# A change to a kernel

A Trainium2 kernel in raw Bass. Each change is traced through the code before it is run; then its result is given, and at the end why.

## The inputs

From the reference program:

~~~python
D_MODEL = 1024
BATCH = 1
SEQ = 512
DEPTH = 1
CHUNK = 64
N_ATTN_HEADS = 8
HEAD_DIM = 64
ATTN_WIDTH = N_ATTN_HEADS * HEAD_DIM
CONV_GROUPS = 8
CONV_WIDTH_CH = 512
CONV_K = 3
Q_BLOCK = 128
FFN_HIDDEN = int(math.ceil(8 * D_MODEL / 3 / 256) * 256)
RMS_EPS = 1e-6
_COLS = [ATTN_WIDTH, ATTN_WIDTH, ATTN_WIDTH, N_ATTN_HEADS,
         CONV_WIDTH_CH, CONV_WIDTH_CH, CONV_WIDTH_CH,
         D_MODEL, D_MODEL]
IN_COLS = sum(_COLS)
_SPLITS = list(np.cumsum(_COLS)[:-1])
N_MIXERS = 2
EXPAND = 2
BRANCH = EXPAND * D_MODEL
EPS = 1e-6
DA_HEAD = 64
DA_HEADS = BRANCH // (2 * DA_HEAD)
DA_VDIM = 2 * DA_HEAD
S5_GROUP = 16
S5_GROUPS = BRANCH // S5_GROUP
S5_STATE = 64
S5_CHUNK = 128
DT_MIN = 1e-3
DT_MAX = 1e-1
_drawn_inputs = setup_inputs
def setup_inputs(seed=0):
    out = dict(first_inputs(seed))
    for name, value in second_inputs(seed + 1).items():
        if name != "x":
            out[name + "_2"] = value
    return out
def setup_inputs(seed=0):
    import zlib
    import numpy as np
    out = dict(_drawn_inputs(seed))
    spreads = {}
    factors = {'l0_norm_g_2': 5.251,
     'l0_q_norm_g_2': 8.0,
     'l0_k_norm_g_2': 8.0,
     'l0_lam_q1_2': 8.0,
     'l0_lam_k1_2': 8.0,
     'l0_lam_q2_2': 38.344,
     'l0_lam_k2_2': 30.376,
     'l0_head_norm_g_2': 25.613}
    for name, (base, spread) in spreads.items():
        noise = np.random.default_rng([zlib.crc32(name.encode()), seed]).standard_normal(out[name].shape)
        drawn = base * np.exp(spread * noise) if base else spread * noise
        out[name] = __import__('jax').numpy.asarray(drawn.astype(out[name].dtype))
    for name, factor in factors.items():
        out[name] = (out[name] * factor).astype(out[name].dtype)
    return out
~~~

## The kernel

This version passes the check below. Parts that the changes do not touch are left out, as marked.

~~~python
from contextlib import ExitStack
import concourse.bass as bass
from concourse import mybir
F32 = mybir.dt.float32
F32R = mybir.dt.float32r
ACT = mybir.ActivationFunctionType
ALU = mybir.AluOpType
AX_X = mybir.AxisListType.X
P = 128
S = 512
D = 1024
TB = S // P
KD = D // P
FF = 2816
KF = FF // P
E2 = 2048
EPS = 1e-6
MASKED = -1e37
H1 = 8
H2 = 16
LAM0 = 0.2
QSEG = [0, 128, 384, 768]
KSEG = [0, 512, 896, 1152]
CAUSAL = 1280
C_Q, C_K, C_V, C_F, C_GB, C_GC, C_HC, C_SC, C_SA = 0, 512, 1024, 1536, 1544, 2056, 2568, 3080, 4104
class Queues:
    ENGINES = ("pe", "act", "dve", "pool", "sp")
    def __init__(self, nc, ctx):
        self.nc, self.ctx = nc, ctx
        self.prog = {e: [] for e in self.ENGINES}
        self.sems, self.count, self.reached = {}, {}, {}
    def _sem(self, name):
        if name not in self.sems:
            self.sems[name] = self.ctx.enter_context(self.nc.semaphore(name))
            self.count[name] = 0
        return self.sems[name]
    def wait(self, eng, *marks):
        for m in marks:
            if m is None:
                continue
            if isinstance(m, list):
                self.wait(eng, *m)
                continue
            name, value = m
            if self.reached.get((eng, name), 0) >= value:
                continue
            self.reached[(eng, name)] = value
            sem = self.sems[name]
            self.prog[eng].append(lambda e, sem=sem, value=value: e.wait_ge(sem, value))
    def do(self, eng, name, fn, *marks):
        self.wait(eng, *marks)
        if name is None:
            self.prog[eng].append(fn)
            return None
        name = f"{eng}_{name}"
        sem = self._sem(name)
        self.count[name] += 1
        self.prog[eng].append(lambda e: fn(e).then_inc(sem, 1))
        return name, self.count[name]
    def dma(self, eng, name, out, in_, *marks, **how):
        self.wait(eng, *marks)
        name = f"dma_{name}"
        sem = self._sem(name)
        self.count[name] += 16
        self.prog[eng].append(lambda e: e.dma_start(out, in_, **how).then_inc(sem, 16))
        return name, self.count[name]
class Bank:
    def __init__(self, t):
        self.t, self.free = t, []
def row_bc(ap, n):
    return ap.rearrange("(a d) -> a d", a=1).to_broadcast([P, n])
def build(nc, A, out, x1_d, x2_d, ot_d):
    with ExitStack() as ctx:
        q = Queues(nc, ctx)
        def sbuf(stack, name, shape, dt=F32):
            return stack.enter_context(nc.sbuf_tensor(name, shape, dt))
        banks = [Bank(ctx.enter_context(nc.psum_tensor(f"ps{i}", [P, 512], F32))) for i in range(8)]
        PJ, SB, TBK = banks[0:4], banks[4:6], banks[6:8]
        ident = sbuf(ctx, "ident", [P, P])
        tab = sbuf(ctx, "tab", [P, S])
        gqk = sbuf(ctx, "gqk", [P, 512])
        lam = sbuf(ctx, "lam", [P, 8])
        gh = sbuf(ctx, "gh", [P, 2])
        raw = [sbuf(ctx, f"raw{i}", [P, 2048]) for i in range(3)]
        whi = [sbuf(ctx, f"whi{i}", [P, 2048], F32R) for i in range(2)]
        wlo = [sbuf(ctx, f"wlo{i}", [P, 2048], F32R) for i in range(2)]
        hth = sbuf(ctx, "hth", [P, KD, S], F32R)
        htl = sbuf(ctx, "htl", [P, KD, S], F32R)
        st = sbuf(ctx, "st", [P, 64])
        neghalf = sbuf(ctx, "neghalf", [P, 8])
        c_mem = [q.do("pool", "const", lambda e: e.memset(neghalf[:], -0.5)),
# ... lines 92 to 100 left out
        halves = []
        def half(nk, ncols, parts, dst=None, after=None):
            halves.append(dict(nk=nk, nc=ncols, parts=parts, dst=dst, after=after, lo={}, done=None, split=0,
                               steps=0, pre=[len(halves) + 1], eng="dve"))
            return len(halves) - 1
        def kview(w, k0, nk, c0, ncols):
            return w.rearrange("(k p) n -> p k n", p=P)[:, k0:k0 + nk, c0:c0 + ncols]
        state = dict(dma=0)
        def load(n):
            while state["dma"] <= min(n, len(halves) - 1):
                i = state["dma"]
                h = halves[i]
                if i >= 3 and halves[i - 3]["split"] < halves[i - 3]["nk"]:
                    break
                before = halves[i - 3]["read"] if i >= 3 else None
                rv = raw[i % 3][:, 0:h["nk"] * h["nc"]].rearrange("p (k n) -> p k n", n=h["nc"])
                for c, nk, k0, src in h["parts"]:
                    h["in"] = q.dma("sp", f"raw{i % 3}", rv[:, k0:k0 + nk, c:c + src.shape[2]], src, before,
                                    h["after"]() if h["after"] else None)
                state["dma"] += 1
# ... lines 121 to 149 left out
        owners = []
        def mms(bank, triples, first, last, waits=()):
            q.wait("pe", *waits)
            if first:
                q.wait("pe", bank.free)
            mark = None
            for i, (o, l, r, w) in enumerate(triples):
                fin = i == len(triples) - 1
                mark = q.do("pe", "mm" if fin else None, lambda e, o=o, l=l, r=r, a=(first and i == 0), z=(last and fin):
                            e.matmul(o, l, r, start=a, stop=z), w)
            return mark
        def unit(n, total, bank, kts, c0, nat, xh, xl, kx, first, last, tok=slice(0, S), ready=None, per=2):
            h = halves[n]
            load(n + 3)
            q.wait("pe", ready)
            mark = None
            for i0 in range(0, len(kts), per):
# ... lines 167 to 191 left out
        HTH, HTL = (lambda k: hth[:, k, :]), (lambda k: htl[:, k, :])
        ht_ready = [None]
        def rsqrt_mean(n, src, dst, width, *marks):
            a = q.do("dve", "var", lambda e: e.tensor_scalar(dst, src, 1.0 / width, EPS, ALU.mult, ALU.add), *marks)
            return q.do("pool", "pow", lambda e: e.tensor_tensor(dst, dst, neghalf[:, 0:n], ALU.pow), a, c_mem)
        def square_sum(src, junk, acc, *marks):
            m = q.do("act", "sq", lambda e: e.activation(junk, src, ACT.Square, accum_out=acc), *marks, junked[0])
            junked[0] = m
            return m
        junked = [None]
        def hi_lo(name, src, hi, lo, *marks, scale=1.0):
            a = q.do("act", name, lambda e: e.activation(hi, src, ACT.Copy, scale=scale), *marks)
            if isinstance(scale, float) and scale == 1.0:
                return q.do("dve", name, lambda e: e.tensor_tensor(lo, src, hi.bitcast(F32), ALU.subtract), a, *marks)
            return q.do("dve", name, lambda e: e.scalar_tensor_tensor(lo, src, scale, hi.bitcast(F32), ALU.mult,
                                                                      ALU.subtract), a, *marks)
        def transpose_ht(tb, xn, xn_mark, b0, b1):
            for i, b in enumerate((b0, b1)):
                q.wait("pe", xn_mark, c_ident, b.free)
                for k in range(4):
                    kk = 4 * i + k
# ... lines 213 to 219 left out
            return tr, z
        def finish(gen):
            while True:
                try:
                    next(gen)
                except StopIteration as e:
                    return e.value
        def advance(gen, n):
            for _ in range(n):
                next(gen, None)
        def merge(a, na, b, nb):
            live, due = True, 0
            for _ in a:
                due += nb
                while live and due >= na:
                    due -= na
                    live = next(b, b) is not b
            finish(b)
# ... lines 238 to 242 left out
            def x_load(tb):
                xm[tb] = q.dma("act", f"xr{tb}", xs[tb], x_src[tb], xs_free[tb](), x_src_mark)
# ... lines 245 to 292 left out
        def both(stack, name, shape):
            with ExitStack() as c:
                plain = sbuf(c, f"{name}_f", shape)
            return plain, sbuf(stack, name, shape, F32R)
# ... lines 297 to 305 left out
        ptl_f, ptl = both(mix, "ptl", [P, CAUSAL])
# ... lines 307 to 318 left out
        wfr = sbuf(mix, "wfr", [P, 64])
        wfh = sbuf(mix, "wfh", [P, 64], F32R)
        wfl = sbuf(mix, "wfl", [P, 64], F32R)
        tab0 = sbuf(mix, "tab0", [P, S])
        zt = sbuf(mix, "zt", [P, S + 2])
        ucx = ExitStack()
        utri = sbuf(ucx, "utri", [P, S])
        ucx.close()
        cv = sbuf(mix, "cv", [P, S])
        def flat(t):
            return t.rearrange("p a b -> p (a b)")
# ... lines 330 to 369 left out
        def boundary_halves(n, dst_b, dst_d):
            halves[n - 1]["dst"], halves[n + 1]["dst"] = dst_b, dst_d
            halves[n - 3]["pre"] = [n - 2, n - 1]
            for i in range(n - 2, n):
                halves[i]["pre"] = [i + 2]
            halves[n]["pre"], halves[n + 1]["pre"] = [n + 2], []
            for i in range(n, n + 3):
                halves[i]["eng"] = "pool"
# ... lines 378 to 388 left out
        small = [q.dma("act", "small", wfr[:].rearrange("p (k n) -> p k n", n=H1), kview(w_in, 0, 8, C_F, H1)),
                 q.dma("act", "small", bfb[:], row_bc(A["b_f"][0], H1))]
        for j in range(3):
            small.append(q.dma("act", "small", cwt[:, :, j:j + 1].rearrange("p c a -> p (c a)"),
                               A["conv_w"][0][j].rearrange("(c p) -> p c", p=P),
                               allow_slow_non_contiguous=True))
        gains = pth_f[:, 0:384].rearrange("p (a d) -> p a d", d=64)
        for i, nme in enumerate(("l0_q_norm_g_2", "l0_k_norm_g_2", "l0_lam_q1_2", "l0_lam_k1_2", "l0_lam_q2_2",
                                 "l0_lam_k2_2")):
            q.dma("act", "small", gains[:, i, :], row_bc(A[nme], 64))
        small = q.dma("act", "small", gh[:, 0:1], A["l0_head_norm_g_2"].rearrange("(p a) -> p a", a=1))
        load(2)
        c_u = q.do("pool", "const", lambda e: e.memset(utri[:], 1.0))
        c_u = q.do("pool", "const", lambda e: e.affine_select(
            out=utri[:], in_=utri[:], compare_op=ALU.is_ge, fill=0.0, base=0, pattern=[[1, S]],
            channel_multiplier=-1), c_u)
        c_t0 = q.do("pool", "const", lambda e: e.memset(tab0[:], 0.0))
        c_t0 = q.do("pool", "const", lambda e: e.affine_select(
            out=tab0[:], in_=tab0[:], compare_op=ALU.is_ge, fill=MASKED, base=384, pattern=[[-1, S]],
            channel_multiplier=1), c_t0)
        ht_marks = []
        def start():
            xn = {}
            def normed(tb):
                s = square_sum(xs[tb], bt[1][:, 0:D], st[:, 8 * tb:8 * tb + 1], xin[tb], warm)
                rs = rsqrt_mean(1, st[:, 8 * tb:8 * tb + 1], st[:, 8 * tb + 1:8 * tb + 2], D, s)
                xn[tb] = q.do("dve", "xn", lambda e: e.scalar_tensor_tensor(
                    xs[tb], xs[tb], st[:, 8 * tb + 1:8 * tb + 2], gpre[:], ALU.mult, ALU.mult), rs, s, g_pre)
            def turned(tb):
                tr, z = transpose_ht(tb, xs[tb], xn[tb], SB[tb % 2], TBK[tb % 2])
                ht_marks.append(z)
                return tr
# ... lines 421 to 441 left out
        start()
        def proj_qk(which):
            dh, dl, sc = ((qh, ql, 0.125), (kh, kl, 1.0))[which]
            for half_i in range(2):
                n = 2 + 2 * which + half_i
                for j in range(4):
                    b = PJ[j]
                    mm = yield from unit(n, 16, b, range(4), P * j, False, HTH, HTL, 4 * half_i, half_i == 0,
                                         half_i == 1, ready=ht_marks)
                    if half_i == 1:
                        old = halves[3]["done"] if which else None
                        z = hi_lo("qk", b.t[:], dh[:, j, :], dl[:, j, :], mm, old, scale=sc)
                        b.free = [z]
                        qk_done[j] = z
                    yield
        finish(proj_qk(0))
        a = q.do("act", "wf", lambda e: e.activation(wfh[:], wfr[:], ACT.Copy), small)
        wf = q.do("dve", "wf", lambda e: e.tensor_tensor(wfl[:], wfr[:], wfh[:].bitcast(F32), ALU.subtract), a, small)
        i8 = q.do("act", "wf", lambda e: e.activation(id8[:], ident[0:H1, 0:H1], ACT.Copy), c_ident)
        fb, cb = TBK
        for tb in range(TB):
            tk = slice(P * tb, P * tb + P)
            o = fb.t[:, 8 * tb:8 * tb + 8]
            tr = []
            for k in range(KD):
                w = slice(8 * k, 8 * k + 8)
                tr += [(o, hth[:, k, tk], wfh[:, w], None), (o, htl[:, k, tk], wfh[:, w], None),
                       (o, hth[:, k, tk], wfl[:, w], None)]
            fm = mms(fb, tr, True, True, (ht_marks, wf))
        bfv = bfb[:].rearrange("p (a d) -> p a d", a=1).to_broadcast([P, TB, H1])
        t = q.do("dve", "f", lambda e: e.tensor_tensor(fx[:].rearrange("p (a d) -> p a d", a=TB),
                                                       fb.t[:, 0:32].rearrange("p (a d) -> p a d", a=TB), bfv,
                                                       ALU.add), fm, small)
        fb.free = [t]
        a = q.do("act", "f", lambda e: e.activation(fe[:], fx[:], ACT.Abs), t)
        a = q.do("act", "f", lambda e: e.activation(fe[:], fe[:], ACT.Exp, scale=-1.0), a)
        a = q.do("act", "f", lambda e: e.activation(fe[:], fe[:], ACT.Ln, bias=1.0), a)
        lf = q.do("dve", "f", lambda e: e.scalar_tensor_tensor(logf[:], fx[:], 0.0, fe[:], ALU.min, ALU.subtract), a, t)
        g8 = gqk[:].rearrange("p (a d) -> p a d", d=64)
        gv = lambda i: gains[:, i:i + 1, :].to_broadcast([P, 4, 64])
        q.do("dve", "lam", lambda e: e.tensor_scalar(g8[:, 0:4, :], gv(0), 0.125, None, ALU.mult), small)
        q.do("dve", "lam", lambda e: e.tensor_copy(g8[:, 4:8, :], gv(1)))
        gp = q.do("dve", "lam", lambda e: e.tensor_scalar(gh[:, 1:2], gh[:, 0:1], 0.5 * (1.0 - LAM0), None, ALU.mult))
        for i in range(2):
            t = q.do("dve", "lam", lambda e, i=i: e.tensor_tensor_reduce(
                out=ptl_f[:, 64 * i:64 * i + 64], in0=gains[:, 2 + 2 * i, :], in1=gains[:, 3 + 2 * i, :],
                scale=1.0, scalar=0.0, op0=ALU.mult, op1=ALU.add, accum_out=lam[:, i:i + 1]))
        a = q.do("act", "lam", lambda e: e.activation(lam[:, 2:4], lam[:, 0:2], ACT.Exp), t)
        t = q.do("dve", "lam", lambda e: e.tensor_tensor(lam[:, 4:5], lam[:, 3:4], lam[:, 2:3], ALU.subtract), a)
        lm = q.do("dve", "lam", lambda e: e.tensor_scalar(lam[:, 5:6], lam[:, 4:5], -LAM0, None, ALU.add), t)
        kproj = proj_qk(1)
        advance(kproj, 8)
        for tb in range(TB):
            ct = mms(cb, [(cb.t[0:H1, P * tb:S], logf[:, 8 * tb:8 * tb + 8], utri[:, 0:S - P * tb], None)],
                     tb == 0, tb == TB - 1, (lf, c_u))
        for qb in range(TB):
            cqm = mms(fb, [(fb.t[:, 8 * qb:8 * qb + 8], utri[:, P * (qb - tb):P * (qb - tb) + P],
                            logf[:, 8 * tb:8 * tb + 8], None) for tb in range(qb + 1)], True, True)
        ctm = hi_lo("ct", cb.t[0:H1, :], cth, ctl, ct, scale=-1.0)
        cb.free = [ctm]
        cqd = q.do("dve", "ct", lambda e: e.tensor_copy(cq[:], fb.t[:, 0:32]), cqm)
        fb.free = [cqd]
        finish(kproj)
        g1 = q.dma("act", "gpost", gpost[:], row_bc(A["norm_mix_post"][0], D), ht_marks)
        g2 = q.dma("act", "gpre", gpre[:], row_bc(A["norm_ffn_pre"][0], D), ht_marks)
        tbk = [0]
        def next_t():
            tbk[0] += 1
            return TBK[tbk[0] % 2]
        ya_done = []
        def proj_conv():
            n = n_cv
            pad = q.do("pool", "pad", lambda e: e.memset(zt[:, 0:2], 0.0))
            cvm = [pad, ct, cqm, halves[2]["done"]]
            for j in range(4):
                for half_i in range(2):
                    for i in range(3):
                        b = PJ[i]
                        mm = yield from unit(n, 12, b, range(4), P * i, False, HTH, HTL, 4 * half_i, half_i == 0,
                                             half_i == 1)
                        if half_i == 1:
                            if i == 0:
                                a = q.do("act", "gc", lambda e, b=b: e.activation(zt[:, 2:S + 2], b.t[:], ACT.Copy),
                                         mm, cvm)
                                b.free = [a]
                            elif i == 1:
                                z = q.do("dve", "z", lambda e, b=b: e.tensor_tensor(zt[:, 2:S + 2], b.t[:],
                                                                                    zt[:, 2:S + 2], ALU.mult), mm, a)
                                b.free = [z]
                                c = q.do("dve", "cv", lambda e, j=j: e.tensor_scalar(
                                    cv[:], zt[:, 0:S], cwt[:, j, 0:1], None, ALU.mult), z, pad, small, cvm)
                                for s in (1, 2):
                                    c = q.do("dve", "cv", lambda e, j=j, s=s: e.scalar_tensor_tensor(
                                        cv[:], zt[:, s:S + s], cwt[:, j, s:s + 1], cv[:], ALU.mult, ALU.add), c, z)
                            else:
                                c = q.do("dve", "cv", lambda e, b=b: e.tensor_tensor(cv[:], cv[:], b.t[:], ALU.mult),
                                         c, mm)
                                b.free = [c]
                                cvm = hi_lo("ya", cv[:], yah[:, j, :], yal[:, j, :], c, cvm)
                                ya_done.append(cvm)
                        yield
                    n += 1
        yb_done = []
        bt_used, sx_used, pt_used = [ht_marks, ht_marks], [ht_marks, ht_marks], [lm]
        def attn1():
            bias, pn, pt, sums, mq = {}, {}, {}, {}, {}
            def row_bias(h):
                s = h % 2
                b = next_t()
                l8 = id8[:, h:h + 1].to_broadcast([H1, P])
                bm = mms(b, [(b.t[:], l8, cth, None), (b.t[:], l8, ctl, None)], True, True, (ctm, i8))
                for qb in range(TB):
                    n = P * (qb + 1)
                    bias[h] = q.do("dve", "bias", lambda e, qb=qb, n=n: e.scalar_tensor_tensor(
                        bt[s][:, QSEG[qb]:QSEG[qb] + n], b.t[:, 0:n], cq[:, 8 * qb + h:8 * qb + h + 1],
                        tab0[:, 384 - P * qb:S], ALU.add, ALU.add), bm, cqd, c_t0, bt_used[s])
                b.free = [bias[h]]
            def scores(h, qb):
                j, r, s = h // 2, slice(64 * (h % 2), 64 * (h % 2) + 64), h % 2
                n = P * (qb + 1)
                b = SB[qb % 2]
                qs, o = slice(P * qb, n), b.t[:, 0:n]
                mm = mms(b, [(o, qh[r, j, qs], kh[r, j, 0:n], None), (o, qh[r, j, qs], kl[r, j, 0:n], None),
                             (o, ql[r, j, qs], kh[r, j, 0:n], None)], True, True, (qk_done[j],))
                mq[h] = mm
                sl = sx[s][:, QSEG[qb]:QSEG[qb] + n]
                c = 4 * s + qb
                t = q.do("dve", "max", lambda e: e.tensor_tensor_reduce(
                    out=sl, in0=o, in1=bt[s][:, QSEG[qb]:QSEG[qb] + n], scale=-1.0, scalar=3e38, op0=ALU.add,
                    op1=ALU.min, accum_out=nm[:, c:c + 1]), mm, bias[h], sx_used[s])
                b.free = [t]
                bt_used[s] = t
                sums[h, qb] = q.do("act", "exp", lambda e: e.activation(
                    sl, sl, ACT.Exp, bias=nm[:, c:c + 1], scale=-1.0, accum_out=ls[:, c:c + 1]), t)
            def divide(h, qb):
                s = h % 2
                c = 4 * s + qb
                sl = sx[s][:, QSEG[qb]:QSEG[qb] + P * (qb + 1)]
                rr = q.do("dve", "rl", lambda e: e.reciprocal(rl[:, c:c + 1], ls[:, c:c + 1]), sums[h, qb])
                pn[h, qb] = q.do("act", "pn", lambda e: e.activation(sl, sl, ACT.Copy, scale=rl[:, c:c + 1]), rr)
            def turn(h, kb):
                s = h % 2
                sx_used[s], pt[h, kb] = transposed(sx[s], lambda qb: pn[h, qb], kb, pth, ptl, pt_used[0])
            def times_v(h):
                j, r = h // 2, slice(64 * (h % 2), 64 * (h % 2) + 64)
                vc = slice(P * j, P * j + P)
                b = next_t()
                tr = []
                for kb in range(TB):
                    o = b.t[:, P * kb:S]
                    ks = slice(KSEG[kb], KSEG[kb] + S - P * kb)
                    tr += [(o, vh[:, kb, vc], pth[:, ks], pt[h, kb]), (o, vl[:, kb, vc], pth[:, ks], None),
                           (o, vh[:, kb, vc], ptl[:, ks], None)]
                mm = mms(b, tr, True, True, (v_done,))
                pt_used[0] = mm
                z = hi_lo("yb", b.t[r, :], qh[r, j, :], ql[r, j, :], mm, mq[h])
                b.free = [z]
                yb_done.append(z)
# ... lines 600 to 620 left out
                    times_v(h - 1)
                    yield
        def transposed(p, ready, kb, pth, ptl, pt_free):
            b = next_t()
            q.wait("pe", b.free)
            for qb in range(kb, TB):
                c = QSEG[qb] + P * kb
                tr = q.do("pe", "pt" if qb == TB - 1 else None, lambda e, qb=qb, c=c: e.transpose(
                    b.t[:, P * (qb - kb):P * (qb - kb) + P], p[:, c:c + P], ident[:]), ready(qb))
            n = S - P * kb
            hi, lo = pth[:, KSEG[kb]:KSEG[kb] + n], ptl[:, KSEG[kb]:KSEG[kb] + n]
            z = hi_lo("pt", b.t[:, 0:n], hi, lo, tr, pt_free)
            b.free = [z]
            return tr, z
# ... lines 635 to 637 left out
        YAH, YAL = (lambda k: yah[:, k, :]), (lambda k: yal[:, k, :])
        YBH, YBL = (lambda k: qh[:, k, :]), (lambda k: ql[:, k, :])
# ... lines 640 to 676 left out
        def out_unit(n, bank, xh, xl, k0, first, last, tb, ready=None):
            nk = halves[n]["nk"]
            return unit(n, 4 * nk, bank, range(nk), 0, True, xh, xl, k0, first, last, tok=slice(P * tb, P * tb + P),
                        ready=ready)
# ... lines 681 to 691 left out
        def ffn_alloc():
            mix.close()
            gpost = sbuf(ffn, "gpost_f", [P, D])
            gpre = sbuf(ffn, "gpre_f", [P, D])
            guh_f, guh = both(ffn, "guh", [P, KF, S])
            gul_f, gul = both(ffn, "gul", [P, KF, S])
            xf = [sbuf(ffn, f"xf{i}", [P, D]) for i in range(2)]
            tf = [sbuf(ffn, f"tf{i}", [P, D]) for i in range(2)]
            return gpost, gpre, guh, gul, guh_f, gul_f, xf, tf
# ... lines 701 to 722 left out
        def gate_up_out():
            silu = {}
            for item in gate_up():
                if item is not None:
                    t, j, b, mm, old = item
                    i = t % 2
                    if t < 2:
                        silu[i] = activate(tf[i], b, mm, tfm[i], old)
                    else:
                        tfm[i] = gated(tf[i], b, mm, silu[i], 2 * j + i, tfm[i], old)
                        gu_done.append(tfm[i])
                yield
        def activate(t, b, mm, *marks):
            a = q.do("act", "silu", lambda e: e.activation(t[:, 0:512], b.t[:], ACT.Silu), mm, *marks)
            b.free = [a]
            return a
        def gated(t, b, mm, a, k, *marks):
            c = q.do("dve", "gu", lambda e: e.tensor_tensor(t[:, 512:1024], t[:, 0:512], b.t[:], ALU.mult), mm, a,
                     *marks)
            b.free = [c]
            return hi_lo("gu", t[:, 512:1024], guh[:, k, :], gul[:, k, :], c, *marks)
# ... lines 744 to 754 left out
        GUH, GUL = (lambda k: guh[:, k, :]), (lambda k: gul[:, k, :])
# ... lines 756 to 783 left out
        px, ab, qkh, qkl, sq2, qn, pth2, ptl2, ots, og, v2h, v2l, zs = att_alloc()
        xo = [flat(v2h[0][0][:, :, :]), flat(v2l[0][0][:, :, :]), flat(zs[0][:, :, :]), px[0][:, 0:D]]
        x12 = [sq2[0][1], sq2[2][1]], [sq2[1][1], qn[0][1]]
        sq2, qn = [t[0] for t in sq2], [t[0] for t in qn]
# ... lines 788 to 795 left out
        def ot_half(i, dst):
            half(4, 512, [(0, 4, 0, ot_v[4 * i:4 * i + 4].rearrange("h p s -> p h s"))], dst=dst,
                 after=lambda: [ot_stored[4 * i + k] for k in range(4)])
            return len(halves) - 1
        def wo_half(c, k):
            return half(4, 512, [(0, 4, 0, kview(w_out2, 4 * k, 4, 512 * c, 512))])
# ... lines 802 to 814 left out
        def oth(k):
            return (hth[:, k, :] if k < 8 else qkh[0][:, k - 8, :] if k < 12 else
                    (x12[0][0][:], x12[0][1][:], qkh[1][:, 0, :], qkh[1][:, 1, :])[k - 12])
        def otl(k):
            return (htl[:, k, :] if k < 8 else qkl[0][:, k - 8, :] if k < 12 else
                    (x12[1][0][:], x12[1][1][:], qkl[1][:, 0, :], qkl[1][:, 1, :])[k - 12])
        qk_done2 = [[] for _ in range(8)]
        v_done2 = [[] for _ in range(8)]
        z_done2 = [[] for _ in range(8)]
        qk_used, v_used = {}, {}
        def ffn_read():
            assert halves[n_dn + 11]["done"]
            return [halves[n_dn + 11]["done"], junked[0]]
        qn_wait, qn_used = [], [None] * 3
        def qk_norm(g, tb, b, mm):
            s = tb % 3
            sq, x = sq2[s][:], qn[s][:]
            free = [qn_used[s], ffn_read()]
            a = q.do("act", "qsq", lambda e: e.activation(sq, b.t[:], ACT.Square), mm, free)
            r = rq[:, s, :]
            t = q.do("dve", "qss", lambda e: e.tensor_reduce(
                out=r, in_=sq.rearrange("p (a d) -> p a d", d=64), axis=AX_X, op=ALU.add), a, free)
            rs = rsqrt_mean(8, r, r, 64, t)
            rb = r.rearrange("p (a d) -> p a d", d=1).to_broadcast([P, 8, 64])
            qn_wait.append((g, tb, b, s, x, rb, rs, [mm, a, free]))
            if len(qn_wait) > 1:
                qk_scale(qn_wait[-2])
        def qk_scale(item):
            g, tb, b, s, x, rb, rs, m = item
            c = q.do("dve", "qn", lambda e: e.tensor_tensor(
                x.rearrange("p (a d) -> p a d", d=64), b.t[:].rearrange("p (a d) -> p a d", d=64), rb, ALU.mult), rs, m)
            b.free = [m[1], c]
            qn_done[g, tb] = q.do("pool", "qg", lambda e: e.tensor_tensor(x, x, gqk[:], ALU.mult), c, gp)
        qn_done = {}
        def qk_transpose():
            g, tb, _, s, x, _, _, _ = qn_wait.pop(0)
            b = next_t()
            q.wait("pe", b.free, qn_done[g, tb])
            for i in range(4):
                tr = q.do("pe", "qt" if i == 3 else None, lambda e, i=i: e.transpose(
                    b.t[:, P * i:P * i + P], x[:, P * i:P * i + P], ident[:]))
            bv = b.t[:].rearrange("p (i t) -> p i t", i=4)
            hi, lo = qkh[g % 2][:, :, P * tb:P * tb + P], qkl[g % 2][:, :, P * tb:P * tb + P]
            z = hi_lo("qk2", bv, hi, lo, tr, qk_used[g - 2] if g >= 2 else ffn_read())
            b.free = [z]
            qn_used[s] = [tr]
            qk_done2[g].append(z)
        def v_out(g, tb, b, mm):
            i2 = g % 2
            hi, lo, zz = v2h[i2][:, tb, :], v2l[i2][:, tb, :], zs[i2][:, tb, :]
            before = v_used[g - 2] if g >= 2 else att_free
            a = q.do("act", "v2", lambda e: e.activation(hi, b.t[:, 0:256], ACT.Copy), mm, before)
# ... lines 867 to 874 left out
        def proj2(g):
            n = n_at + 4 * g
            if g == 0:
                order = [(i, tb) for tb in range(TB) for i in range(2)]
            else:
                order = [(i, tb) for i in range(2) for tb in range(TB)]
            for i, tb in order:
                mm = yield from unit(n + i, 16, PJ[tb], range(4), 0, True, HTH, HTL, 4 * i, i == 0, i == 1,
                                     tok=slice(P * tb, P * tb + P), ready=ht_marks[tb])
                if i == 1:
                    qk_norm(g, tb, PJ[tb], mm)
                    if tb >= 2:
                        qk_transpose()
                yield
            tail = [lambda: qk_scale(qn_wait[-1]), qk_transpose, qk_transpose]
            for i in range(2):
                for tb in range(TB):
                    mm = yield from unit(n + 2 + i, 16, PJ[tb], range(4), 0, True, HTH, HTL, 4 * i, i == 0, i == 1,
                                         tok=slice(P * tb, P * tb + P), ready=ht_marks)
                    if tail:
                        tail.pop(0)()
                    if i == 1:
                        v_out(g, tb, PJ[tb], mm)
                    yield
        px_used = [None] * 4
        pt_used2, og_used = [None], [None]
        ab_used, ab_done, ots_used = [None, None], {}, [None, None]
        sums2, mq2, pn2, pt2, og_done = {}, {}, {}, {}, {}
        ot_done = {}
        def alibi(h):
            s = h % 2
            slope = float(2.0 ** (-8.0 * (h + 1) / H2))
            ab_done[h] = q.do("pool", "ab", lambda e: e.tensor_scalar(ab[s][:], tab[:], slope, None, ALU.mult), c_tab,
                              ab_used[s], att_free)
        def scores2(h, qb):
            g, hh, s = h // 2, h % 2, h % 2
            i2 = g % 2
            n = P * (qb + 1)
            qs = slice(P * qb, n)
            cs = slice(QSEG[qb], QSEG[qb] + n)
            mx = []
            for m in range(2):
                r = slice(64 * m, 64 * m + 64)
                o = SB[m].t[:, 0:n]
                qhi, qlo = qkh[i2][r, hh, qs], qkl[i2][r, hh, qs]
                khi, klo = qkh[i2][r, 2 + hh, 0:n], qkl[i2][r, 2 + hh, 0:n]
                mx.append(mms(SB[m], [(o, qhi, khi, None), (o, qhi, klo, None), (o, qlo, khi, None)], True, True,
                              (qk_done2[g],)))
            mq2[h] = mx[1]
            for m in range(2):
                reduce_max(h, qb, m, mx[m], cs, n)
            ab_used[s] = SB[1].free
        def reduce_max(h, qb, m, mm, cs, n):
            s = h % 2
            o, sl = SB[m].t[:, 0:n], px[2 * s + m][:, cs]
            c = 8 * s + 2 * qb + m
            t = q.do("dve", "max", lambda e: e.tensor_tensor_reduce(
                out=sl, in0=o, in1=ab[s][:, 384 - P * qb:S], scale=-1.0, scalar=3e38, op0=ALU.add, op1=ALU.min,
                accum_out=nm2[:, c:c + 1]), mm, ab_done[h], px_used[2 * s + m], att_free)
            SB[m].free = [t]
            sums2[h, qb, m] = q.do("act", "exp", lambda e: e.activation(
                sl, sl, ACT.Exp, bias=nm2[:, c:c + 1], scale=-1.0, accum_out=ls2[:, c:c + 1]), t)
        def combine(h, qb):
            s = h % 2
            c = 8 * s + 2 * qb
            cs = slice(QSEG[qb], QSEG[qb] + P * (qb + 1))
            p0, p1 = px[2 * s][:, cs], px[2 * s + 1][:, cs]
            rr = q.do("dve", "rl", lambda e: e.reciprocal(rl2[:, c:c + 2], ls2[:, c:c + 2]), sums2[h, qb, 0],
                      sums2[h, qb, 1])
            rm = q.do("dve", "rl", lambda e: e.tensor_scalar(rl2[:, c + 1:c + 2], rl2[:, c + 1:c + 2], lam[:, 5:6], None,
                                                             ALU.mult), rr, lm)
            t = q.do("act", "p1", lambda e: e.activation(p1, p1, ACT.Copy, scale=rl2[:, c + 1:c + 2]), rm)
            pn2[h, qb] = q.do("dve", "pn", lambda e: e.scalar_tensor_tensor(p0, p0, rl2[:, c:c + 1], p1, ALU.mult,
                                                                            ALU.add), t, rr)
            px_used[2 * s + 1] = pn2[h, qb]
        def turn2(h, kb):
            s = h % 2
            px_used[2 * s], pt2[h, kb] = transposed(px[2 * s], lambda qb: pn2[h, qb], kb, pth2, ptl2,
                                                    [pt_used2[0], att_free])
        def times_v2(h):
            g, hh = h // 2, h % 2
            i2 = g % 2
            vc = slice(P * hh, P * hh + P)
            b = next_t()
            q.wait("pe", b.free)
            for qb in range(TB):
                o = b.t[:, P * qb:P * qb + P]
# ... lines 962 to 972 left out
            rs = rsqrt_mean(4, hn[:, 0:4], hn[:, 4:8], P, t)
            og_wait.append((h, b, mm, rs, t, vc))
        og_wait = []
        def gate():
# ... lines 977 to 987 left out
                v_used[g] = [mm, z]
        def turn_out(h):
            s = h % 2
            b = next_t()
            q.wait("pe", b.free, og_done[h])
            for qb in range(TB):
                tr = q.do("pe", "ot" if qb == TB - 1 else None, lambda e, qb=qb: e.transpose(
                    b.t[:, P * qb:P * qb + P], og[:, qb, :], ident[:]))
            og_used[0] = [tr, og_done[h]]
            if h < 12:
                a = q.do("act", "ot", lambda e: e.activation(ots[s][:], b.t[:], ACT.Copy, scale=gh[:, 1:2]),
                         tr, ots_used[s], gp, att_free)
                b.free = [a]
                ots_used[s] = q.dma("act", f"ot{s}", ot_v[h], ots[s][:], a)
                ot_stored[h] = ots_used[s]
            else:
                ot_done[h] = hi_lo("ot", b.t[:], oth(h), otl(h), tr, gp, qk_used[7] if h >= 14 else qn_used,
                                   scale=gh[:, 1:2])
                b.free = [ot_done[h]]
# ... lines 1007 to 1046 left out
        def slots(a, b):
            for h in range(a, b):
                yield from slot(h)
        def w2_units(c, k, tbs=range(TB)):
            ready = [halves[n_ot[k]]["lo"][i] for i in range(4)] if k < 3 else [ot_done[12 + i] for i in range(4)]
            for tb in tbs:
                mm = yield from out_unit(n_w2[c, k], (PJ, SB + TBK)[c][tb], oth, otl, 4 * k, k == 0, k == 3, tb,
                                         ready=ready)
                if k == 3:
                    y_out(c, tb, mm)
                yield
        def w2_first():
            for k in range(3):
                yield from w2_units(0, k)
            yield from w2_units(1, 0, range(2))
        att_free = []
        ht_marks.clear()
        gen = proj2(0)
        block_end(n_dn + 10, False, m0, GUH, GUL, 12, None, x1_v, x1_stored, x2_v,
# ... lines 1066 to 1078 left out
        def x_back():
            for tb in range(TB):
                xb.append(q.dma("act", f"x2{tb}", xo[tb], x2_v[tb], x2_stored, px_used[0] if tb == 3 else v_used[6]))
        xb, out_sent = [], []
        def y_out(c, tb, mm):
            cs = slice(512 * c, 512 * c + 512)
            bk = (PJ, SB + TBK)[c][tb]
            a = q.do("dve", "y", lambda e: e.tensor_tensor(xo[tb][:, cs], xo[tb][:, cs], bk.t[:], ALU.add), mm, xb[tb])
            out_sent.append(q.dma("sp", "out", o_v[tb][:, cs], xo[tb][:, cs], a))
        def last_slots():
            yield from slots(14, 17)
            x_back()
            yield from slots(17, 18)
        merge(w2_first(), 28, last_slots(), 27)
        finish(w2_units(1, 0, range(2, 4)))
        for c, k in ((1, 1), (1, 2), (0, 3), (1, 3)):
            finish(w2_units(c, k))
        q.wait("sp", out_sent[-1])
        q.wait("sp", x1_stored, x2_stored, ots_used)
        att.close()
        block = ctx.enter_context(nc.Block())
        @block.tensor
        def _(e):
            for f in q.prog["pe"]:
                f(e)
        @block.scalar
        def _(e):
            for f in q.prog["act"]:
                f(e)
        @block.vector
        def _(e):
            for f in q.prog["dve"]:
                f(e)
        @block.gpsimd
        def _(e):
            for f in q.prog["pool"]:
                f(e)
        @block.sync
        def _(e):
            for f in q.prog["sp"]:
                f(e)
NAMES = ["x", "norm_mix_pre", "norm_mix_post", "w_in", "b_f", "conv_w", "w_branch", "w_out", "norm_ffn_pre",
         "norm_ffn_post", "w_gate_up", "w_down", "l0_norm_g_2", "l0_w_in_2", "l0_q_norm_g_2", "l0_k_norm_g_2",
         "l0_lam_q1_2", "l0_lam_k1_2", "l0_lam_q2_2", "l0_lam_k2_2", "l0_head_norm_g_2", "l0_w_out_2"]
def kernel(**inputs):
# ... lines 1124 to 1127 left out
    arrays, A = {}, {}
    for name in NAMES:
        a = np.ascontiguousarray(inputs[name])
        arrays[f"in_{name}"] = a
        A[name] = nc.dram_tensor(f"in_{name}", a.shape, F32, kind="ExternalInput").ap()
    out = nc.dram_tensor("out_dram", (1, S, D), F32, kind="ExternalOutput").ap()
    x1_d = nc.dram_tensor("x1_dram", (S, D), F32, kind="Internal").ap()
    x2_d = nc.dram_tensor("x2_dram", (S, D), F32, kind="Internal").ap()
    ot_d = nc.dram_tensor("ot_dram", (E2, S), F32, kind="Internal").ap()
# ... lines 1137 to 1140 left out
~~~

## The check

Each version is built for the chip and then run in the instruction-level simulator with its race detector on. The run must end, and the outputs must be finite and agree with the reference within bounds. A version can fail by a data race, a semaphore race, a deadlock, NaN or inf, wrong values, a read of memory that it has not written, or a refusal by the build. The simulator fills memory that was never written with NaN and refuses most reads of bytes that still belong to an earlier tile. The race detector takes semaphore waits and drains, with what follows from them, as order. Queue order serves between TensorE's matmuls and transposes, except in the row-tile case below; on another engine it does not order a compute instruction's write after an earlier compute instruction's read, whatever the distance. It also counts as data races, when nothing orders them, two engines on one PSUM bank and 32-partition quadrant, reads included; two matmuls from different row tiles of one tiling mode into one bank and quadrant; and two Pool instructions in which different Q7 cores both read or both write the same 16 partitions, the cores being counted from each operand's start partition. A wait on an engine's compute instruction covers its earlier compute instructions. Most reads of SBUF or PSUM bytes last written under another tensor's name are refused, padding included.

## Change 1, to the kernel above

~~~diff
--- before.py
+++ after.py
@@ -78,9 +78,8 @@
         PJ, SB, TBK = banks[0:4], banks[4:6], banks[6:8]
         ident = sbuf(ctx, "ident", [P, P])
         tab = sbuf(ctx, "tab", [P, S])
-        gqk = sbuf(ctx, "gqk", [P, 512])
         lam = sbuf(ctx, "lam", [P, 8])
-        gh = sbuf(ctx, "gh", [P, 2])
+        gh = sbuf(ctx, "gh", [P, 4])
         raw = [sbuf(ctx, f"raw{i}", [P, 2048]) for i in range(3)]
         whi = [sbuf(ctx, f"whi{i}", [P, 2048], F32R) for i in range(2)]
         wlo = [sbuf(ctx, f"wlo{i}", [P, 2048], F32R) for i in range(2)]
@@ -320,10 +319,9 @@
         wfh = sbuf(mix, "wfh", [P, 64], F32R)
         wfl = sbuf(mix, "wfl", [P, 64], F32R)
         tab0 = sbuf(mix, "tab0", [P, S])
+        with ExitStack() as c:
+            utri = sbuf(c, "utri", [P, S])
         zt = sbuf(mix, "zt", [P, S + 2])
-        ucx = ExitStack()
-        utri = sbuf(ucx, "utri", [P, S])
-        ucx.close()
         cv = sbuf(mix, "cv", [P, S])
         def flat(t):
             return t.rearrange("p a b -> p (a b)")
@@ -393,9 +391,11 @@
                                A["conv_w"][0][j].rearrange("(c p) -> p c", p=P),
                                allow_slow_non_contiguous=True))
         gains = pth_f[:, 0:384].rearrange("p (a d) -> p a d", d=64)
-        for i, nme in enumerate(("l0_q_norm_g_2", "l0_k_norm_g_2", "l0_lam_q1_2", "l0_lam_k1_2", "l0_lam_q2_2",
-                                 "l0_lam_k2_2")):
+        for i, nme in enumerate(("l0_lam_q1_2", "l0_lam_k1_2", "l0_lam_q2_2", "l0_lam_k2_2")):
             q.dma("act", "small", gains[:, i, :], row_bc(A[nme], 64))
+        for i, nme in enumerate(("l0_q_norm_g_2", "l0_k_norm_g_2")):
+            for r in (0, 64):
+                q.dma("act", "small", gh[r:r + 64, 2 + i:3 + i], A[nme].rearrange("(p a) -> p a", a=1))
         small = q.dma("act", "small", gh[:, 0:1], A["l0_head_norm_g_2"].rearrange("(p a) -> p a", a=1))
         load(2)
         c_u = q.do("pool", "const", lambda e: e.memset(utri[:], 1.0))
@@ -459,15 +459,20 @@
         wf = q.do("dve", "wf", lambda e: e.tensor_tensor(wfl[:], wfr[:], wfh[:].bitcast(F32), ALU.subtract), a, small)
         i8 = q.do("act", "wf", lambda e: e.activation(id8[:], ident[0:H1, 0:H1], ACT.Copy), c_ident)
         fb, cb = TBK
+        tr = []
+        for k in range(KD):
+            w = slice(8 * k, 8 * k + 8)
+            tr += [(cb.t[0:H1, :], wfh[:, w], hth[:, k, :], None), (cb.t[0:H1, :], wfh[:, w], htl[:, k, :], None),
+                   (cb.t[0:H1, :], wfl[:, w], hth[:, k, :], None)]
+        fm = mms(cb, tr, True, True, (ht_marks, wf))
+        ft = q.do("act", "ft", lambda e: e.activation(cv[0:H1, :], cb.t[0:H1, :], ACT.Copy), fm, c_mem)
+        cb.free = [ft]
+        kproj = proj_qk(1)
+        advance(kproj, 2)
+        q.wait("pe", fb.free, ft)
         for tb in range(TB):
-            tk = slice(P * tb, P * tb + P)
-            o = fb.t[:, 8 * tb:8 * tb + 8]
-            tr = []
-            for k in range(KD):
-                w = slice(8 * k, 8 * k + 8)
-                tr += [(o, hth[:, k, tk], wfh[:, w], None), (o, htl[:, k, tk], wfh[:, w], None),
-                       (o, hth[:, k, tk], wfl[:, w], None)]
-            fm = mms(fb, tr, True, True, (ht_marks, wf))
+            fm = q.do("pe", "ft" if tb == TB - 1 else None, lambda e, tb=tb: e.transpose(
+                fb.t[:, 8 * tb:8 * tb + 8], cv[0:H1, P * tb:P * tb + P], ident[0:H1, 0:H1]))
         bfv = bfb[:].rearrange("p (a d) -> p a d", a=1).to_broadcast([P, TB, H1])
         t = q.do("dve", "f", lambda e: e.tensor_tensor(fx[:].rearrange("p (a d) -> p a d", a=TB),
                                                        fb.t[:, 0:32].rearrange("p (a d) -> p a d", a=TB), bfv,
@@ -477,19 +482,15 @@
         a = q.do("act", "f", lambda e: e.activation(fe[:], fe[:], ACT.Exp, scale=-1.0), a)
         a = q.do("act", "f", lambda e: e.activation(fe[:], fe[:], ACT.Ln, bias=1.0), a)
         lf = q.do("dve", "f", lambda e: e.scalar_tensor_tensor(logf[:], fx[:], 0.0, fe[:], ALU.min, ALU.subtract), a, t)
-        g8 = gqk[:].rearrange("p (a d) -> p a d", d=64)
-        gv = lambda i: gains[:, i:i + 1, :].to_broadcast([P, 4, 64])
-        q.do("dve", "lam", lambda e: e.tensor_scalar(g8[:, 0:4, :], gv(0), 0.125, None, ALU.mult), small)
-        q.do("dve", "lam", lambda e: e.tensor_copy(g8[:, 4:8, :], gv(1)))
+        q.do("dve", "lam", lambda e: e.tensor_scalar(gh[:, 2:3], gh[:, 2:3], 0.125, None, ALU.mult), small)
         gp = q.do("dve", "lam", lambda e: e.tensor_scalar(gh[:, 1:2], gh[:, 0:1], 0.5 * (1.0 - LAM0), None, ALU.mult))
         for i in range(2):
             t = q.do("dve", "lam", lambda e, i=i: e.tensor_tensor_reduce(
-                out=ptl_f[:, 64 * i:64 * i + 64], in0=gains[:, 2 + 2 * i, :], in1=gains[:, 3 + 2 * i, :],
+                out=ptl_f[:, 64 * i:64 * i + 64], in0=gains[:, 2 * i, :], in1=gains[:, 2 * i + 1, :],
                 scale=1.0, scalar=0.0, op0=ALU.mult, op1=ALU.add, accum_out=lam[:, i:i + 1]))
         a = q.do("act", "lam", lambda e: e.activation(lam[:, 2:4], lam[:, 0:2], ACT.Exp), t)
         t = q.do("dve", "lam", lambda e: e.tensor_tensor(lam[:, 4:5], lam[:, 3:4], lam[:, 2:3], ALU.subtract), a)
         lm = q.do("dve", "lam", lambda e: e.tensor_scalar(lam[:, 5:6], lam[:, 4:5], -LAM0, None, ALU.add), t)
-        kproj = proj_qk(1)
         advance(kproj, 8)
         for tb in range(TB):
             ct = mms(cb, [(cb.t[0:H1, P * tb:S], logf[:, 8 * tb:8 * tb + 8], utri[:, 0:S - P * tb], None)],
@@ -504,15 +505,15 @@
         finish(kproj)
         g1 = q.dma("act", "gpost", gpost[:], row_bc(A["norm_mix_post"][0], D), ht_marks)
         g2 = q.dma("act", "gpre", gpre[:], row_bc(A["norm_ffn_pre"][0], D), ht_marks)
-        tbk = [0]
-        def next_t():
-            tbk[0] += 1
-            return TBK[tbk[0] % 2]
+        turns = [0]
+        def next_bank():
+            turns[0] += 1
+            return (SB[0], TBK[0], SB[1], TBK[1])[turns[0] % 4]
         ya_done = []
         def proj_conv():
             n = n_cv
-            pad = q.do("pool", "pad", lambda e: e.memset(zt[:, 0:2], 0.0))
-            cvm = [pad, ct, cqm, halves[2]["done"]]
+            pad = q.do("pool", "pad", lambda e: e.memset(zt[:, 0:2], 0.0), ct, cqm)
+            cvm = [pad, fm, halves[2]["done"]]
             for j in range(4):
                 for half_i in range(2):
                     for i in range(3):
@@ -547,7 +548,7 @@
             bias, pn, pt, sums, mq = {}, {}, {}, {}, {}
             def row_bias(h):
                 s = h % 2
-                b = next_t()
+                b = next_bank()
                 l8 = id8[:, h:h + 1].to_broadcast([H1, P])
                 bm = mms(b, [(b.t[:], l8, cth, None), (b.t[:], l8, ctl, None)], True, True, (ctm, i8))
                 for qb in range(TB):
@@ -559,7 +560,7 @@
             def scores(h, qb):
                 j, r, s = h // 2, slice(64 * (h % 2), 64 * (h % 2) + 64), h % 2
                 n = P * (qb + 1)
-                b = SB[qb % 2]
+                b = next_bank()
                 qs, o = slice(P * qb, n), b.t[:, 0:n]
                 mm = mms(b, [(o, qh[r, j, qs], kh[r, j, 0:n], None), (o, qh[r, j, qs], kl[r, j, 0:n], None),
                              (o, ql[r, j, qs], kh[r, j, 0:n], None)], True, True, (qk_done[j],))
@@ -585,7 +586,7 @@
             def times_v(h):
                 j, r = h // 2, slice(64 * (h % 2), 64 * (h % 2) + 64)
                 vc = slice(P * j, P * j + P)
-                b = next_t()
+                b = next_bank()
                 tr = []
                 for kb in range(TB):
                     o = b.t[:, P * kb:S]
@@ -621,7 +622,7 @@
                     times_v(h - 1)
                     yield
         def transposed(p, ready, kb, pth, ptl, pt_free):
-            b = next_t()
+            b = next_bank()
             q.wait("pe", b.free)
             for qb in range(kb, TB):
                 c = QSEG[qb] + P * kb
@@ -827,6 +828,8 @@
             return [halves[n_dn + 11]["done"], junked[0]]
         qn_wait, qn_used = [], [None] * 3
         def qk_norm(g, tb, b, mm):
+            if tb > 0:
+                qk_scale(qn_wait[-1])
             s = tb % 3
             sq, x = sq2[s][:], qn[s][:]
             free = [qn_used[s], ffn_read()]
@@ -837,25 +840,29 @@
             rs = rsqrt_mean(8, r, r, 64, t)
             rb = r.rearrange("p (a d) -> p a d", d=1).to_broadcast([P, 8, 64])
             qn_wait.append((g, tb, b, s, x, rb, rs, [mm, a, free]))
-            if len(qn_wait) > 1:
-                qk_scale(qn_wait[-2])
         def qk_scale(item):
             g, tb, b, s, x, rb, rs, m = item
-            c = q.do("dve", "qn", lambda e: e.tensor_tensor(
+            qn_done[g, tb] = q.do("dve", "qn", lambda e: e.tensor_tensor(
                 x.rearrange("p (a d) -> p a d", d=64), b.t[:].rearrange("p (a d) -> p a d", d=64), rb, ALU.mult), rs, m)
-            b.free = [m[1], c]
-            qn_done[g, tb] = q.do("pool", "qg", lambda e: e.tensor_tensor(x, x, gqk[:], ALU.mult), c, gp)
+            b.free = [m[1], qn_done[g, tb]]
         qn_done = {}
         def qk_transpose():
             g, tb, _, s, x, _, _, _ = qn_wait.pop(0)
-            b = next_t()
+            b = next_bank()
             q.wait("pe", b.free, qn_done[g, tb])
             for i in range(4):
                 tr = q.do("pe", "qt" if i == 3 else None, lambda e, i=i: e.transpose(
                     b.t[:, P * i:P * i + P], x[:, P * i:P * i + P], ident[:]))
             bv = b.t[:].rearrange("p (i t) -> p i t", i=4)
-            hi, lo = qkh[g % 2][:, :, P * tb:P * tb + P], qkl[g % 2][:, :, P * tb:P * tb + P]
-            z = hi_lo("qk2", bv, hi, lo, tr, qk_used[g - 2] if g >= 2 else ffn_read())
+            free = qk_used[g - 2] if g >= 2 else ffn_read()
+            parts = [(bv[:, 2 * i:2 * i + 2, :], *(t[g % 2][:, 2 * i:2 * i + 2, P * tb:P * tb + P] for t in (qkh, qkl)),
+                      gh[:, 2 + i:3 + i]) for i in range(2)]
+            for src, hi, lo, gain in parts:
+                a = q.do("act", "qk2", lambda e, src=src, hi=hi, gain=gain: e.activation(hi, src, ACT.Copy, scale=gain),
+                         tr, gp, free)
+            for src, hi, lo, gain in parts:
+                z = q.do("dve", "qk2", lambda e, src=src, hi=hi, lo=lo, gain=gain: e.scalar_tensor_tensor(
+                    lo, src, gain, hi.bitcast(F32), ALU.mult, ALU.subtract), a, tr, free)
             b.free = [z]
             qn_used[s] = [tr]
             qk_done2[g].append(z)
@@ -913,25 +920,26 @@
             qs = slice(P * qb, n)
             cs = slice(QSEG[qb], QSEG[qb] + n)
             mx = []
+            bk = [next_bank(), next_bank()]
             for m in range(2):
                 r = slice(64 * m, 64 * m + 64)
-                o = SB[m].t[:, 0:n]
+                o = bk[m].t[:, 0:n]
                 qhi, qlo = qkh[i2][r, hh, qs], qkl[i2][r, hh, qs]
                 khi, klo = qkh[i2][r, 2 + hh, 0:n], qkl[i2][r, 2 + hh, 0:n]
-                mx.append(mms(SB[m], [(o, qhi, khi, None), (o, qhi, klo, None), (o, qlo, khi, None)], True, True,
+                mx.append(mms(bk[m], [(o, qhi, khi, None), (o, qhi, klo, None), (o, qlo, khi, None)], True, True,
                               (qk_done2[g],)))
             mq2[h] = mx[1]
             for m in range(2):
-                reduce_max(h, qb, m, mx[m], cs, n)
-            ab_used[s] = SB[1].free
-        def reduce_max(h, qb, m, mm, cs, n):
+                reduce_max(h, qb, m, bk[m], mx[m], cs, n)
+            ab_used[s] = bk[1].free
+        def reduce_max(h, qb, m, b, mm, cs, n):
             s = h % 2
-            o, sl = SB[m].t[:, 0:n], px[2 * s + m][:, cs]
+            o, sl = b.t[:, 0:n], px[2 * s + m][:, cs]
             c = 8 * s + 2 * qb + m
             t = q.do("dve", "max", lambda e: e.tensor_tensor_reduce(
                 out=sl, in0=o, in1=ab[s][:, 384 - P * qb:S], scale=-1.0, scalar=3e38, op0=ALU.add, op1=ALU.min,
                 accum_out=nm2[:, c:c + 1]), mm, ab_done[h], px_used[2 * s + m], att_free)
-            SB[m].free = [t]
+            b.free = [t]
             sums2[h, qb, m] = q.do("act", "exp", lambda e: e.activation(
                 sl, sl, ACT.Exp, bias=nm2[:, c:c + 1], scale=-1.0, accum_out=ls2[:, c:c + 1]), t)
         def combine(h, qb):
@@ -955,7 +963,7 @@
             g, hh = h // 2, h % 2
             i2 = g % 2
             vc = slice(P * hh, P * hh + P)
-            b = next_t()
+            b = next_bank()
             q.wait("pe", b.free)
             for qb in range(TB):
                 o = b.t[:, P * qb:P * qb + P]
@@ -988,7 +996,7 @@
                 v_used[g] = [mm, z]
         def turn_out(h):
             s = h % 2
-            b = next_t()
+            b = next_bank()
             q.wait("pe", b.free, og_done[h])
             for qb in range(TB):
                 tr = q.do("pe", "ot" if qb == TB - 1 else None, lambda e, qb=qb: e.transpose(
@@ -1058,7 +1066,6 @@
         def w2_first():
             for k in range(3):
                 yield from w2_units(0, k)
-            yield from w2_units(1, 0, range(2))
         att_free = []
         ht_marks.clear()
         gen = proj2(0)
@@ -1089,9 +1096,8 @@
             yield from slots(14, 17)
             x_back()
             yield from slots(17, 18)
-        merge(w2_first(), 28, last_slots(), 27)
-        finish(w2_units(1, 0, range(2, 4)))
-        for c, k in ((1, 1), (1, 2), (0, 3), (1, 3)):
+        merge(w2_first(), 24, last_slots(), 27)
+        for c, k in ((1, 0), (1, 1), (1, 2), (0, 3), (1, 3)):
             finish(w2_units(c, k))
         q.wait("sp", out_sent[-1])
         q.wait("sp", x1_stored, x2_stored, ots_used)
~~~

### Trace

**1. Hunks in order.**
- `gqk` (2048 bytes per partition) goes; `gh` grows from two to four columns.
- `utri` is allocated and released before `zt`, so it overlays `zt`; it used to overlay `cv`.
- The q and k gains are loaded twice each into `gh` columns 2 and 3 at partitions 0 and 64. `gains` rows 0 to 3 hold the four lambda vectors.
- The forget projection goes to `cb.t[0:H1, :]`, is copied to `cv[0:H1, :]` and transposed into `fb`. `proj_qk(1)` starts two steps earlier.
- The gain products over `gqk` become one scaling of `gh[:, 2:3]`; lambda indices move.
- `next_t` becomes `next_bank` over SB[0], TBK[0], SB[1], TBK[1]. `pad` waits for `ct, cqm`; the first `cvm` holds `fm`.
- `row_bias`, `scores`, `times_v`, `transposed`, `scores2`, `times_v2`, `turn_out` and `qk_transpose` use the rotation.
- `qk_scale` moves to the head of `qk_norm`; the Pool multiply goes; the gain is applied after the transpose.
- `w2_first` loses its two units of (1, 0).

**2. Aliasing of `utri`, `zt` and `cv`.** `utri` takes 2048 bytes at one base and `zt` takes 2056 at the same base, with `cv` beyond. Could `zt` be written while `utri` is still read? The last readers of `utri` are the `ct` and `cqm` matmuls. `pad` now carries `ct, cqm`. The other writers are ACT `gc`, which waits `cvm`, which contains `pad`, and DVE `z`, which waits `gc`, so the order follows transitively. `zt[:, 0:S]` is read only after `pad` and `z`, so all its bytes then carry the name `zt`.

**3. `cv` as a transpose source.** ACT `ft` writes `cv[0:8, :]`, and PE waits `ft` before the transposes that read exactly those eight partitions. The next writer is DVE `cv` at j = 0, with marks `z, pad, small, cvm`; `cvm` contains `fm`, by then rebound to the last transpose's mark `pe_ft`. That wait covers the three earlier transposes.

**4. Forget projection shapes.** Stationary `wfh[:, w]` is [128, 8] and moving `hth[:, k, :]` is [128, 512], giving [8, 512], one bank. There are 24 matmuls, with start on the first and stop on the last. Each transpose takes [8, 128] and `ident[0:8, 0:8]` to [128, 8]; tb = 0 fills columns 0:8, tb = 1 fills 8:16 and tb = 3 fills 24:32. DVE reads `fb.t[:, 0:32]`, the former layout. All four transposes use row tile 0, and none accumulates, so a cleared written-bit harms no neighbour. `c_ident` was waited for by PE in the visible start of `transpose_ht`.

**5. Banks `cb` and `fb`.** `mms(cb, ...)` waits `cb.free`; afterwards `cb.free = [ft]`, and the `ct` group at tb = 0 waits it. `q.wait("pe", fb.free, ft)` guards the transposes; DVE `f` waits `fm` and sets `fb.free`, which `cqm` waits. ACT and PE never meet on one bank unsynchronised.

**6. Early `kproj`.** The body of `unit` is partly left out. `merge` used 28 for 14 units, suggesting two steps a unit, so ten advances would reach half 5 with j = 0. Its `old = halves[3]["done"]` comes from the finished q projection. Can a cycle arise? Every visible mark is emitted before the wait naming it, so the emission order is itself a valid schedule. `kproj` uses PJ only.

**7. Gain DMAs.** `row_bc` proves each gain vector one-dimensional with 64 values; the new view is [64, 1] onto `gh[0:64]` and `gh[64:128]`. The columns are disjoint. All raise `dma_small` by 16, and the final `small` is the full total, so no intermediate count is used. As the Trainium skill says for DMA completion, only the full count shows that all data has landed. DVE waits `small` before scaling column 2; `gp` is a later DVE instruction and so covers it.

**8. Gain arithmetic.** After the transpose, partition p of block i holds column 128i + p, whose gain index is p mod 64. Blocks 0 and 1 are q, 2 and 3 are k. `parts` pairs slices 0:2 with `gh[:, 2:3]` (0.125 times the q gain) and 2:4 with `gh[:, 3:4]`. The products match those of `gqk`. Lambda reads rows 0, 1 and then 2, 3, which are q1·k1 and q2·k2.

**9. New split instructions.** ACT reads PSUM with a [P, 1] scale and writes SBUF. DVE has one PSUM tensor input, one SBUF tensor and a pointer scalar, which is within the one-PSUM-input limit of the Trainium skill's PSUM page. Do ACT and DVE collide on the bank? Both ACT pieces are emitted first, and both DVE pieces wait `a`, the second, which covers the first. Lambda variables are bound as defaults. `b.free = [z]` covers both DVE pieces, and ACT through `a`. DVE's read of `gh[:, 2:3]` follows `gp` through `a`.

**10. `qk_scale` timing.** At tb = 1 it scales item 0. At tb = 2 it scales item 1, then item 0 is popped. At tb = 3 the list is [1, 2] and `[-1]` is item 2. The tail scales item 3 and transposes items 2 and 3. Each pop finds `qn_done`. For reuse of slot 0 at tb = 3, `qn_used[0]` is the transpose that waited DVE `qn`, itself behind the reduction; `sq`, `x` and `r` are all protected. PJ[3] is released at the tail's first call, before its V unit.

**11. The rotation.** With four banks, does any caller return one with a stale `free`? `row_bias`, `scores`, `times_v`, `transposed`, `turn_out` and `qk_transpose` set `b.free` before returning. `scores2` takes two consecutive, distinct banks and frees both inside `reduce_max`. Its row tiles 0 and 64 now visit changing banks, but each group starts behind `bank.free`, a DVE read that waited the previous matmul.

**12. The held bank.** `times_v2` stores `b` in `og_wait`, and the consumer is `gate`. Its release line, and the number of `next_bank` calls before it in `slot`, are left out. The fourth later call would return the same bank. One `scores2` plus one other call makes three, which is safe; two `scores2` would not be. The printed lines show no such sequence, so this stays an open risk. `block_end` and `chain` could likewise hold SB banks while `qk_transpose` runs; those lines are also absent.

**13. End of the kernel.** Banks SB and TBK are taken by `w2_units(1, 0)` only after `merge` has finished the slots, so no long accumulation shares the rotation there. The half order stays (0,0), (0,1), (0,2), (1,0), (1,1), (1,2), (0,3), (1,3). Twelve units give 24 steps.

**14. Weighing.** No printed line leads to a failure. The riskiest new accesses are the score matmuls into rotating banks. They close through `mms`'s `q.wait("pe", bank.free)`, except that the held bank of step 12 rests on unseen lines; if it fails there, a data race comes first. The removal of the early (1, 0) units fits the sharing of SB. The forecast is a pass.

Verdict before the run: it passes the check (chance of passing: 77 in 100).

### Result

The version passed the check.

## Why change 1 passed

A near version failed with a data race:

~~~text
PsumBankConflict: PSUM bank conflict (core 0): DVE READ(ps6) and the earlier Activation READ(ps6) both use PSUM bank 6, partitions 0-31, and nothing orders them: the earlier instruction is Activation instruction #558 and engine DVE is only synchronized with Activation instructions through #557.
Prior Instruction I-8730 : ACT Activation out=[dt.float32r@qkh0_set+1024:[[2048, 128], [512, 2], [1, 128]]] in=[dt.float32@ps6_set+256:[[512, 128], [1, 256]], 0, dt.float32@gh_set+3:[[4, 128], [1, 1]], 0] func=ActivationFunctionType.Copy  update:S[act_qk2]++1
[cut]
~~~

From that version to this one:

~~~diff
--- before.py
+++ after.py
@@ -855,8 +855,13 @@
                     b.t[:, P * i:P * i + P], x[:, P * i:P * i + P], ident[:]))
             bv = b.t[:].rearrange("p (i t) -> p i t", i=4)
-            for i in range(2):
-                hi, lo = (t[g % 2][:, 2 * i:2 * i + 2, P * tb:P * tb + P] for t in (qkh, qkl))
-                z = hi_lo("qk2", bv[:, 2 * i:2 * i + 2, :], hi, lo, tr, gp, qk_used[g - 2] if g >= 2 else ffn_read(),
-                          scale=gh[:, 2 + i:3 + i])
+            free = qk_used[g - 2] if g >= 2 else ffn_read()
+            parts = [(bv[:, 2 * i:2 * i + 2, :], *(t[g % 2][:, 2 * i:2 * i + 2, P * tb:P * tb + P] for t in (qkh, qkl)),
+                      gh[:, 2 + i:3 + i]) for i in range(2)]
+            for src, hi, lo, gain in parts:
+                a = q.do("act", "qk2", lambda e, src=src, hi=hi, gain=gain: e.activation(hi, src, ACT.Copy, scale=gain),
+                         tr, gp, free)
+            for src, hi, lo, gain in parts:
+                z = q.do("dve", "qk2", lambda e, src=src, hi=hi, lo=lo, gain=gain: e.scalar_tensor_tensor(
+                    lo, src, gain, hi.bitcast(F32), ALU.mult, ALU.subtract), a, tr, free)
             b.free = [z]
             qn_used[s] = [tr]
~~~

The easiest place to break was `qk_transpose`, where one PSUM bank is now evacuated in two column halves, each with its own gain. In the near version a loop called `hi_lo` twice. That put DVE's subtract for half 0 behind ACT's copy of half 0 only, while ACT's copy of half 1 was free to run. The message names the pair: ACT `Activation` reading `ps6_set+256` with scale at `gh_set+3`, which is half 1, and a DVE read of `ps6`. DVE was synchronized with ACT only through #557, and the half 1 copy is #558. That the DVE read is half 0's subtract is likely; the cut message does not print it.

The halves use different columns, but the rule goes by bank and 32-partition quadrant, reads included. The check states it, and the Trainium skill's PSUM page reports the same collision on trn2.

This version emits both ACT copies first. Both `scalar_tensor_tensor` pieces then wait for `a`, the mark of the second copy, which also covers the first. `b.free = [z]` holds the next user of the bank. In the kernel before the change, one `hi_lo` over the whole bank made a single ACT copy and a single DVE subtract behind it.

The trace in hindsight. Step 9 decided it: it asked whether ACT and DVE collide on the bank and closed that with `a`, the second copy's mark.

One detail of step 11 is false: it calls every `bank.free` a DVE read, but `turn_out` for `h < 12` sets `b.free = [a]`, the mark of ACT's `ot` copy. That copy waited for the transposes into its bank, so the order that step 11 claims still holds. Recounted: 24 projection matmuls, ten advances of `kproj` in all, eight `kproj` units and 12 units giving 24 in `merge` agree with the printed code.

Step 12 rested on left-out lines of `slot`, `gate`, `block_end` and `chain`. The pass shows no such conflict in the run for the held bank, without showing which lines prevent it. Step 6's count of steps per unit was inferred, because `unit` is partly left out.

To carry over. When one PSUM bank's evacuation is split into pieces handled by two engines, check that every piece of one engine is ordered against every piece of the other in the same 32-partition quadrant, as here where the second engine's first piece waits for the first engine's last piece, even where their columns are disjoint.
